# A change to a kernel

A Trainium2 kernel in Tile for eight cores. Each change is traced through the code before it is run; then its result is given, and at the end why.

## The inputs

From the reference program:

~~~python
D_MODEL = 1024
BATCH = 1
SEQ = 512
DEPTH = 1
HEAD_DIM = 64
NSA_HEADS = 8
NSA_KV_GROUPS = 2
NSA_HPG = NSA_HEADS // NSA_KV_GROUPS
CMP_BLOCK = 32
CMP_STRIDE = 16
CMP_HIDDEN = 256
SEL_BLOCK = 64
SEL_TOPK = 16
NSA_WINDOW = 512
Q_BLOCK = 128
FORCE_SCORE = 1e6
DIL_GROUPS = ((128, 1), (512, 4), (2048, 16))
DIL_HPG = 4
DIL_HEADS = DIL_HPG * len(DIL_GROUPS)
DIL_BLOCK = 128
D_FF = -(-8 * D_MODEL // (3 * 256)) * 256
NSA_Q = NSA_HEADS * HEAD_DIM
NSA_KV = 3 * 2 * NSA_KV_GROUPS * HEAD_DIM
NSA_GATE = NSA_HEADS * 3
DIL_QKV = 3 * DIL_HEADS * HEAD_DIM
MERGE_GATE = 2 * D_MODEL
IN_SPLITS = tuple(int(c) for c in np.cumsum([NSA_Q, NSA_KV, NSA_GATE, DIL_QKV]))
D_IN = NSA_Q + NSA_KV + NSA_GATE + DIL_QKV + MERGE_GATE
NSA_OUT = NSA_HEADS * HEAD_DIM
DIL_OUT = DIL_HPG * HEAD_DIM
N_ALIBI = NSA_HEADS + DIL_HEADS
EPS = 1e-6
NEG_INF = -1e30
TINY = 1e-30
kernel_name = "hybrid_nsa_dilated_alibi_trunk"
_drawn_inputs = setup_float32
def setup_float32(seed: int = 0) -> dict:
    key = jax.random.key(0)
    ks = jax.random.split(key, 16)
    def nrm(k, shape, fan):
        return jax.random.normal(k, shape, jnp.float32) * (fan ** -0.5)
    def gain(k, shape):
        return 1.0 + 0.01 * jax.random.normal(k, shape, jnp.float32)
    return {
        "x": jax.random.normal(ks[0], (BATCH, SEQ, D_MODEL), jnp.float32),
        "norm_mix": gain(ks[1], (DEPTH, D_MODEL)),
        "w_in": nrm(ks[2], (DEPTH, D_MODEL, D_IN), D_MODEL),
        "pe_k": 0.1 * jax.random.normal(ks[3], (DEPTH, CMP_BLOCK, HEAD_DIM), jnp.float32),
        "pe_v": 0.1 * jax.random.normal(ks[4], (DEPTH, CMP_BLOCK, HEAD_DIM), jnp.float32),
        "w_ck1": nrm(ks[5], (DEPTH, CMP_BLOCK * HEAD_DIM, CMP_HIDDEN), CMP_BLOCK * HEAD_DIM),
        "w_ck2": nrm(ks[6], (DEPTH, CMP_HIDDEN, HEAD_DIM), CMP_HIDDEN),
        "w_cv1": nrm(ks[7], (DEPTH, CMP_BLOCK * HEAD_DIM, CMP_HIDDEN), CMP_BLOCK * HEAD_DIM),
        "w_cv2": nrm(ks[8], (DEPTH, CMP_HIDDEN, HEAD_DIM), CMP_HIDDEN),
        "w_up_nsa": nrm(ks[9], (DEPTH, NSA_OUT, D_MODEL), NSA_OUT),
        "w_up_dil": nrm(ks[10], (DEPTH, DIL_OUT, D_MODEL), DIL_OUT),
        "w_out": nrm(ks[11], (DEPTH, D_MODEL, D_MODEL), D_MODEL),
        "norm_ffn": gain(ks[12], (DEPTH, D_MODEL)),
        "w_ffn_in": nrm(ks[13], (DEPTH, D_MODEL, 2 * D_FF), D_MODEL),
        "w_ffn_out": nrm(ks[14], (DEPTH, D_FF, D_MODEL), D_FF),
        "norm_final": gain(ks[15], (D_MODEL,)),
    }
def setup_float32(seed=0):
    import zlib
    import numpy as np
    out = dict(_drawn_inputs(seed))
    spreads = {}
    factors = {'norm_mix': 8.0, 'pe_k': 8.0, 'pe_v': 10.514, 'norm_ffn': 33.077, 'norm_final': 32.717}
    for name, (base, spread) in spreads.items():
        noise = np.random.default_rng([zlib.crc32(name.encode()), seed]).standard_normal(out[name].shape)
        drawn = base * np.exp(spread * noise) if base else spread * noise
        out[name] = __import__('jax').numpy.asarray(drawn.astype(out[name].dtype))
    for name, factor in factors.items():
        out[name] = (out[name] * factor).astype(out[name].dtype)
    return out
def setup_inputs():
    return {k: jnp.asarray(v).astype(jnp.bfloat16) for k, v in setup_float32(0).items()}
~~~

## The kernel

This version passes the check below. Parts that the changes do not touch are left out, as marked.

~~~python
import numpy as np
import ml_dtypes
from concourse import mybir
import concourse.bass as bass
from concourse.libnrt import PhysicalAddress, get_dma_mask_from_physical, logical_to_physical_core_id
from concourse.kernels.custom_comms.operand import DstId, remote_transfer
BF = mybir.dt.bfloat16
F16 = mybir.dt.float16
F32 = mybir.dt.float32
ALU = mybir.AluOpType
ACTF = mybir.ActivationFunctionType
AX = mybir.AxisListType
NEG = -1e30
NULL = -1e29
GROUPS = [list(range(8))]
Q, K0, KC, Q0, Q1, Q2, K1, K2, KS, KW = 0, 512, 1024, 1056, 1312, 1568, 1824, 2080, 2336, 2848
QKW, AUGW = 2336, 3360
def input_shard_spec():
    return {}
def _hilo(v):
    hi = v.astype(np.float16)
    lo = (v - hi.astype(np.float64)).astype(np.float16)
    return hi, lo
def _tables():
# ... lines 25 to 29 left out
    def qa(c, off, slope, tt):
        hi, lo = _hilo(-slope * tt)
        aug[c, 0, off:off + len(tt)] = 1
        aug[c, 1, off:off + len(tt)] = 1
        aug[c, 2, off:off + len(tt)] = hi
        aug[c, 3, off:off + len(tt)] = lo
    def ka(c, off, slope, tt):
        hi, lo = _hilo(slope * tt)
        aug[c, 0, off:off + len(tt)] = hi
        aug[c, 1, off:off + len(tt)] = lo
        aug[c, 2, off:off + len(tt)] = 1
        aug[c, 3, off:off + len(tt)] = 1
    posc = np.arange(32) * 16 + 31
    for c in range(8):
        hh, h = c // 2, c % 2
        own = (4 * np.arange(128)[None] + h + 2 * np.arange(2)[:, None]).reshape(-1)
        qa(c, Q, nsa[c], t)
        ka(c, KS, nsa[c], t)
# ... lines 48 to 54 left out
        ka(c, K2, d[2][hh], own)
    m = lambda ok: np.where(ok, 0.0, NEG)
    p = np.arange(128)
    dj = p[:, None] - p[None, :]
    tri = m(dj >= 0)
    tri4 = m((dj >= 0) & (dj % 4 == 0))
    cmN = np.zeros((128, 4, 32))
    for a in range(4):
        cmN[:, a, :] = m((a * 128 + p)[:, None] >= posc[None, :])
    cmN[:, :, 31] = NULL
    cmT = cmN.transpose(2, 1, 0).reshape(32, 512).astype(bf)
    masks = np.concatenate([tri, tri4, tri.T, tri4.T, cmN.reshape(128, 128)], 1).astype(bf)
    dm = np.zeros((2, 128, 514 + 128))
    win = lambda d_: m((d_ >= 0) & (d_ <= 128))
    for h in range(2):
        dm[h, :, 0:514] = win(4 * p[:, None] + h + 2 - np.arange(514)[None, :])
        for r in range(2):
            dm[h, :, 514 + r * 64:578 + r * 64] = win((4 * np.arange(64) + h + 2 * r)[None, :] - p[:, None])
    pair = ((p[:, None] % 64) == (p[None, :] % 64)).astype(np.float32)
    sel = np.zeros((8, 128, 2), np.float32)
    for c in range(8):
        sel[c, :, c % 2] = 1.0
    return (aug.reshape(32, AUGW), masks, dm.astype(bf).reshape(256, -1), pair,
            sel.reshape(1024, 2), np.concatenate([np.eye(128), -np.eye(128)], 1).astype(bf), cmT)
def _p2p(tc, cc, sem, plan):
    for arm in tc.SwitchCoreId([mybir.EngineType.Pool], n=256):
        base = arm.logical - arm.logical % 8
        items = plan(arm.logical % 8)
        per = 16 // len(items)
        taken, sends = 0, []
        for d, dst, src in items:
            pd = logical_to_physical_core_id(base + d, arm.node_id_4, trn_type="TRN2")
            free = get_dma_mask_from_physical(arm.pa.phys, pd) & ~taken
            mask = sum(1 << e for e in [e for e in range(16) if free >> e & 1][:per])
            taken |= mask
            pa = PhysicalAddress.from_phys(pd, node_id=arm.node_id_4)
            sends.append(remote_transfer(dst_ids=[DstId(rid=pa.rid, pnc=pa.pnc)], dma_engine_mask=mask,
                                         remote_sem=sem.sem, src=src, dst=dst))
        cc.remote_dma_fused(sends)
def kernel(tc, ins, outs):
    with tc.manual_schedule():
        _body(tc, ins, outs)
def _body(tc, ins, outs):
    nc = tc.nc
    out = outs[0]
    aug_t, masks_t, dm_t, pair_t, sel_t, id_t, cmT_t = [
        nc.inline_tensor(a, name=f"tb{i}") for i, a in enumerate(_tables())]
    w_in = ins["w_in"][0]
    V, A, P, T, SY = nc.vector, nc.scalar, nc.gpsimd, nc.tensor, nc.sync
    with tc.sbuf_pool(name="sb", bufs=1) as sb, tc.psum_pool(name="ps", bufs=7) as pp:
        cnt = [0]
        def bank(shape, dt=F32):
            cnt[0] += 1
            return pp.tile(shape, dt, name=f"bk{cnt[0]}", tag="bk", bufs=7)
        def st(shape, dt, name, tag=None):
            return sb.tile(shape, dt, name=name, tag=tag or name)
        def mm(o, l, r, s, e):
            T.matmul(o, l, r, start=s, stop=e, skip_group_check=True)
        issued = []
        def ld(dst, src, win=None):
            d = SY.dma_start(out=dst, in_=src)
            issued.append(d.ins)
            if win:
                tc.add_manual_dep(d.ins, issued[-1 - win].name,
                                  mybir.DependencyInfo(mybir.DependencyClass.Sync, mybir.DependencyReason.DATA),
                                  reason="bounded prefetch")
        xt = st([128, 4, 1024], BF, "xt")
        gl = st([16, 128], BF, "gl")
        idb = st([128, 256], BF, "idb")
# ... lines 124 to 129 left out
        pid = SY.partition_id()
# ... lines 131 to 133 left out
        dlv = w_in[:, 1304:3608].rearrange("(k p) (b c) -> p k b c", p=128, c=256)
        def ldw(dst, off, n, win=None):
            ld(dst, w_in[:, bass.ds(off, n)].rearrange("(k p) c -> p k c", p=128), win)
        wA = st([128, 8, 128], BF, "wA")
        wV = st([128, 8, 99], BF, "wV")
        wD = st([128, 8, 6, 64], BF, "wD")
        wD2 = st([128, 8, 2, 64], BF, "wD2")
        wM = st([128, 8, 256], BF, "wM")
        ldw(wA[:, :, 0:64], goff + (mem + mem // 3) * 128, 64)
        ldw(wA[:, :, 64:128], pid * 64, 64)
        ldw(wV[:, :, 0:32], goff + 384 + (mem // 2) * 256 + (mem % 2) * 32, 32)
        ld(wV[:, :, 32:96], dlv[:, :, 6, bass.ds(hoff, 64)])
        ldw(wV[:, :, 96:99], 1280 + pid * 3, 3)
        for b, jj in enumerate((0, 1, 2, 4, 3, 5)):
            ld(wD[:, :, b, :], dlv[:, :, jj, bass.ds(hoff, 64)])
        for b in range(2):
            ld(wD2[:, :, b, :], dlv[:, :, 7 + b, bass.ds(hoff, 64)])
        QK = st([68, QKW], F16, "QK")
        KG = st([68, 2, 512], F16, "KG")
        ld(QK[64:68, :], aug_t[bass.ds(pid * 4, 4), 0:QKW])
        ld(KG[64:68, :, :], aug_t[bass.ds(pid * 4, 4), QKW:AUGW].rearrange("p (b c) -> p b c", b=2))
        dmt = st([128, 642], BF, "dmt")
        ld(dmt[:], dm_t[bass.ds((pid % 2) * 128, 128), :])
        mk = st([128, 384 + 640], BF, "mk")
        ld(mk[:, 384:], masks_t[:])
        wide, dmask, triT, tri4T = mk[:, 0:512], mk[:, 384:640], mk[:, 640:768], mk[:, 768:896]
        ident, nident, cmN = idb[:, 0:128], idb[:, 128:256], mk[:, 896:1024]
        pel = st([8, 128], BF, "pel")
        ld(pel[:, 0:64], ins["pe_k"][0, bass.ds(mem * 8, 8), :])
        ld(pel[:, 64:128], ins["pe_v"][0, bass.ds(mem * 8, 8), :])
        tokm = st([128, 64], F32, "tokm")
        ld(tokm[:], pair_t[:, 0:64])
        selt = st([128, 2], F32, "selt")
        ld(selt[:], sel_t[bass.ds(pid * 128, 128), :])
        ldw(wM[:], 3608 + pid * 256, 256)
        wc = st([128, 8, 256], BF, "wc")
        for i, nm in enumerate(("w_ck1", "w_cv1")):
            ld(wc[i * 64:(i + 1) * 64, :, :],
               ins[nm][0][bass.ds(mem * 512, 512), :].rearrange("(l d) c -> d l c", d=64))
        cmTt = st([32, 512], BF, "cmTt")
        ld(cmTt[:], cmT_t[:])
        cmT = cmTt[:]
        wc2 = st([128, 2, 2, 64], BF, "wc2")
        for i, nm in enumerate(("w_ck2", "w_cv2")):
            ld(wc2[:, i, :, :], ins[nm][0].rearrange("(k p) c -> p k c", p=128))
        W = 3
        wup = st([128, 8, 1024], BF, "wup")
        for q in range(4):
            ld(wup[0:64, 2 * q:2 * q + 2, :], ins["w_up_nsa"][0][q * 128:(q + 1) * 128, :].rearrange("(r p) c -> p r c", p=64), W)
        for q in range(2):
            ld(wup[64:128, 2 * q:2 * q + 2, :], ins["w_up_dil"][0][q * 128:(q + 1) * 128, :].rearrange("(r p) c -> p r c", p=64), W)
        xo = st([128, 512], BF, "xo")
        for hf in range(2):
            ld(xo[hf * 64:(hf + 1) * 64, :], ins["x"][0, bass.ds(pid * 64, 64), hf * 512:(hf + 1) * 512])
        pairm = st([128, 128], F32, "pairm")
        ld(pairm[:], pair_t[:])
        wo = st([128, 8, 1024], BF, "wo")
        for j in range(8):
            ld(wo[:, j, :], ins["w_out"][0][j * 128:(j + 1) * 128, :], W)
        wg = st([128, 8, 2, 352], BF, "wg")
        fv = ins["w_ffn_in"][0].rearrange("(k p) (b c) -> p k b c", p=128, c=2816)
        for q in range(2):
            for b in range(2):
                ld(wg[:, q * 4:q * 4 + 4, b, :], fv[:, q * 4:q * 4 + 4, b, bass.ds(pid * 352, 352)], W)
        wf = st([128, 3, 1024], BF, "wf")
        g3 = st([128, 512], BF, "g3")
        def late_loads(after):
            for kt, n in enumerate((128, 128, 96)):
                ld(wf[0:n, kt, :], ins["w_ffn_out"][0][bass.ds(pid * 352 + kt * 128, n), :])
                tc.add_manual_dep(issued[-1], after.name,
                                  mybir.DependencyInfo(mybir.DependencyClass.Sync, mybir.DependencyReason.DATA),
                                  reason="exchange first")
            for hf in range(2):
                ld(g3[hf * 64:(hf + 1) * 64, :], ins["norm_final"][hf * 512:(hf + 1) * 512].unsqueeze(0).to_broadcast([64, 512]))
        warm = st([1, 2], F32, "warm")
        V.memset(warm[:], 0.0)
        A.activation(warm[:, 1:2], warm[:, 0:1], ACTF.Tanh)
        ones = st([128, 128], BF, "ones")
        V.memset(ones[:], 1.0)
        onesf = st([128, 128], F32, "onesf")
        V.memset(onesf[:], 1.0)
        mhalf = st([128, 1], F32, "mhalf")
        V.memset(mhalf[:], -0.5)
        V.memset(mk[:, 0:384], 0.0)
        vN = st([128, 4, 2, 65], BF, "vN")
# ... lines 219 to 227 left out
        CC = st([128, 528], F16, "CC")
# ... lines 229 to 231 left out
        pwarm = pp.tile([128, 384], F32, name="pwarm", tag="warm", bufs=1)
        def keep_busy(n):
            for _ in range(n):
                mm(pwarm[:], ones[:], mk[:, 0:384], True, True)
# ... lines 236 to 238 left out
        gT = st([128, 16], F32, "gT")
# ... lines 240 to 244 left out
        xs = st([128, 4, 1024], F16, "xs")
        hT = [st([128, 8, 128], F16, f"hT{a}") for a in range(4)]
        hO = st([128, 8, 2, 128], F16, "hO")
        junk = st([128, 1024], BF, "junk")
        junk2 = st([128, 1024], BF, "junk2")
# ... lines 250 to 252 left out
        def norm(a):
            V.tensor_scalar(xs[:, a, :], xt[:, a, :], rr[:, a:a + 1], None, ALU.mult)
            pts[a] = pt = bank([128, 8, 128], F16)
            for k in range(8):
                T.transpose(pt[:, k, :], xs[:, a, k * 128:(k + 1) * 128], id16[:])
        def evac(a, lo, hi):
            V.tensor_tensor(hT[a][:, lo:hi, :], pts[a][:, lo:hi, :], gT[:, lo:hi].unsqueeze(2).to_broadcast([128, hi - lo, 128]), ALU.mult)
        def evac_act(a, lo, hi):
            for k in range(lo, hi):
                A.mul(hT[a][:, k, :], pts[a][:, k, :], gT[:, k:k + 1])
        def ownc(a):
            src = hT[a][:].rearrange("p k (j r h) -> p h k r j", r=2, h=2)[:, bass.ds(par, 1), :, :, :]
            P.tensor_copy(hO[:, :, :, a * 32:(a + 1) * 32], src.rearrange("p a k r j -> p (a k) r j"))
        def projA(a):
            ts = slice(a * 128, (a + 1) * 128)
            for k in range(8):
                mm(pA[:, ts], wA[:, k, :], hT[a][:, k, :], k == 0, k == 7)
            for k in range(8):
                mm(pV[:, a, :], hT[a][:, k, :], wV[:, k, :], k == 0, k == 7)
# ... lines 272 to 305 left out
        VR = st([128, 4, 128], BF, "VR")
        with tc.collective(replica_groups=GROUPS, shared_outs=[CC[:, 0:512], KG[0:64, :, :], VR[:]], sems=3) as cc:
            rk, rv, rp = cc.sems
            passed = cc.remote_sem_update_broadcast(rp).ins
            def kdst(i):
                return (CC[0:64, 0:512], CC[64:128, 0:512], KG[0:64, 0, :], KG[0:64, 1, :])[i]
            _p2p(tc, cc, rk, lambda me: [(me // 4 * 4 + j, kdst(me % 4), ksend[:]) for j in range(4)])
            _p2p(tc, cc, rv, lambda me: [(me // 4 * 4 + j, VR[:, me % 4, :], vsend[:].rearrange("p a c -> p (a c)"))
                                         for j in range(4)])
            cc.wait_inc(rk, 16, acquire=[CC[:, 0:512], KG[0:64, :, :]])
            cc.wait_inc(rp, passed.remote_sem_inc(), acquire=[CC[:, 0:512], KG[0:64, :, :], VR[:]])
            cc.wait_inc(rv, 16, acquire=[VR[:]])
        pDq = bank([128, 2, 256])
        pDk = bank([128, 512])
# ... lines 320 to 322 left out
        def k0_mm(a, k, p0, c0, first, last):
            mm(pDk[p0:p0 + 64, c0:c0 + 128], wD[:, k, 4, :], hT[a][:, k, :], first, last)
# ... lines 325 to 361 left out
        CO = st([128, 8, 31], F16, "CO")
        V.tensor_copy(CO[:], CC[:, bass.ds(vl0, 496)].rearrange("p (n l) -> p l n", l=16)[:, 0:8, :])
        for r, (pa, pb) in enumerate(dil_s):
# ... lines 365 to 370 left out
        gtmp = st([128, 2, 512], F32, "gtmp")
        gsend = st([128, 8, 2, 64], BF, "gsend")
        def gate_bank():
            return bank([128, 512])
        def gate_mm(b, ps, tiles):
            for a in tiles:
                for k in range(8):
                    mm(ps[:, a * 128:(a + 1) * 128], wM[:, k, b * 128:(b + 1) * 128], hT[a][:, k, :], k == 0, k == 7)
        def gate_out(b, ps):
            A.activation(gtmp[:, b, :], ps[:], ACTF.Tanh, scale=0.5)
            P.tensor_scalar(gsend[:, :, b, :], gtmp[:, b, :].rearrange("p (s f) -> p s f", s=8), 0.5, 0.5, ALU.mult, ALU.add)
        mx = st([128, 3, 4], F32, "mx")
        dg = st([128, 3, 4, 128], BF, "dg")
        PT = st([128, 2, 4, 512], BF, "PT")
        oN = []
        def scores(br, tiles):
            for a in tiles:
                n = 128 * (a + 1)
                ps = bank([128, 512])
                mm(ps[:, 0:n], QK[:, Q + a * 128:Q + (a + 1) * 128], KG[:, br - 1, 0:n], True, True)
                V.tensor_tensor_reduce(out=junk[:, 0:n], in0=ps[:, 0:n], in1=wide[:, 384 - 128 * a:512],
                                       scale=1.0, scalar=-3e38, op0=ALU.add, op1=ALU.max,
                                       accum_out=mx[:, br, a:a + 1])
        def diags(br):
            for a in range(4):
                if br == 1:
                    A.mul(dg[:, br, a, :], nident, mx[:, br, a:a + 1])
                else:
                    V.tensor_scalar(dg[:, br, a, :], nident, mx[:, br, a:a + 1], None, ALU.mult)
        def probs(br, kbs):
            ps = bank([128, 512])
            off = 0
            for kb in kbs:
                n = 512 - 128 * kb
                mm(ps[:, off:off + n], KG[:, br - 1, kb * 128:(kb + 1) * 128], QK[:, Q + kb * 128:Q + 512], True, False)
                mm(ps[:, off:off + 128], ident, triT, False, False)
                mm(ps[:, off:off + n], ones[:], dg[:, br, kb:4, :], False, True)
                A.activation(PT[:, br - 1, kb, kb * 128:512], ps[:, off:off + n], ACTF.Exp)
                off += n
        def pvs(br):
            po = bank([128, 4, 65])
            for a in range(4):
                for kb in range(a + 1):
                    mm(po[:, a, :], PT[:, br - 1, kb, a * 128:(a + 1) * 128], vN[:, kb, br - 1, :], kb == 0, kb == a)
            oN.append(po)
# ... lines 416 to 430 left out
        with tc.collective(replica_groups=GROUPS, shared_outs=[hrecv[:]], sems=2) as cc:
            rh, rp = cc.sems
            passed = cc.remote_sem_update_broadcast(rp).ins
            _p2p(tc, cc, rh, lambda me: [(me // 4 * 4 + j, hrecv[:, me % 4, :], hsend[:].rearrange("p b f n -> p (b f n)"))
                                         for j in range(4)])
            cc.wait_inc(rh, 16, acquire=[hrecv[:]])
            cc.wait_inc(rp, passed.remote_sem_inc(), acquire=[hrecv[:]])
        scores(1, (0, 1, 2, 3))
        diags(1)
        P.tensor_copy(vN[:, :, :, 0:64].rearrange("p a b (h c) -> p b h a c", h=2),
                      VR[:].rearrange("p (b h) (a c) -> p b h a c", b=2, a=4))
        pa = bank([128, 4, 2, 64])
        pb = bank([128, 2, 2, 128])
        PD = st([128, 1024], BF, "PD")
# ... lines 445 to 481 left out
        for hf in range(2):
# ... lines 483 to 486 left out
        ps = bank([128, 4, 32])
# ... lines 488 to 514 left out
        PC = st([32, 512], BF, "PC")
# ... lines 516 to 531 left out
        def coef(br, po):
            V.reciprocal(cf[:, br, :], po[:, :, 64])
            V.scalar_tensor_tensor(cf[:, br, :], cf[:, br, :], 1e30, ga[:, :, br], ALU.min, ALU.mult)
        def scaled(br, po, a0, a1):
            V.tensor_tensor(yt[:, br, a0:a1, :], po[:, a0:a1, 0:64],
                            cf[:, br, a0:a1].unsqueeze(2).to_broadcast([128, a1 - a0, 64]), ALU.mult)
# ... lines 538 to 559 left out
        with tc.collective(replica_groups=GROUPS, shared_outs=[yT[:], grecv[:]], sems=2) as cc:
            rg, ry = cc.sems
            i0 = cc.remote_dma_broadcast_einops(grecv[:], gsend[:].rearrange("p s b f -> p s (b f)"),
                                                remote_sem=rg, rearrange="R p S f -> S p R f")
            i1 = cc.remote_dma_broadcast_einops(yT[:], ysrc[:].rearrange("p (s f) -> p s f", s=8),
                                                remote_sem=ry, rearrange="R p S f -> S p R f")
            cc.wait_inc(rg, i0, acquire=[grecv[:]])
            cc.wait_inc(ry, i1, acquire=[yT[:]])
        yD = st([128, 4, 64], BF, "yD")
        ydp = yT[64:128, :, :].rearrange("p (a b) f -> p a b f", b=2)
        d = V.tensor_tensor(yD[64:128, :, :], ydp[:, :, 0, :], ydp[:, :, 1, :], ALU.add)
        late_loads(d.ins)
        gv = grecv[:].rearrange("p r (b f) -> p (r b) f", b=2)
        m1 = st([128, 8, 64], BF, "m1")
        m2 = st([128, 8, 64], BF, "m2")
        mg = st([128, 8, 64], BF, "mg")
        for jh in range(2):
            j4 = slice(jh * 4, jh * 4 + 4)
            ua, ub = bank([128, 4, 64]), bank([128, 4, 64])
            for j in range(4):
                js = slice((jh * 4 + j) * 128, (jh * 4 + j + 1) * 128)
                for r in range(8):
                    mm(ua[:, j, :], wup[0:64, r, js], yT[0:64, r, :], r == 0, r == 7)
                    if r % 2:
                        mm(ub[:, j, :], wup[64:128, r // 2, js], yD[64:128, r // 2, :], r == 1, r == 7)
            V.tensor_tensor(m1[:, j4, :], ua[:], gv[:, jh * 4:jh * 4 + 4, :], ALU.mult)
            V.tensor_tensor(m2[:, j4, :], ub[:], gv[:, 8 + jh * 4:12 + jh * 4, :], ALU.mult)
            V.tensor_tensor(mg[:, j4, :], m1[:, j4, :], m2[:, j4, :], ALU.add)
        x2 = st([128, 512], F32, "x2")
        x2b = st([128, 512], BF, "x2b")
        h2p = [st([128, 4, 64], BF, f"h2p{c}") for c in range(2)]
        hA = [st([128, 8, 256], BF, f"hA{c}") for c in range(2)]
        s2 = st([128, 2], F32, "s2")
        px = [bank([128, 256]), bank([128, 256])]
        def out_mm(c, js):
            for j in js:
                for hf in range(2):
                    o = hf * 512 + c * 256
                    mm(px[c][hf * 64:(hf + 1) * 64, :], mg[:, j, :], wo[:, j, o:o + 256], j == 0, j == 7)
        def flip(c):
            cs = slice(c * 256, (c + 1) * 256)
            V.tensor_tensor(x2b[:, cs], px[c][:], xo[:, cs], ALU.add)
            A.activation(junk2[:, cs], x2b[:, cs], ACTF.Square, accum_out=s2[:, c:c + 1])
            ph2 = bank([128, 2, 128], BF)
            for k in range(2):
                T.transpose(ph2[:, k, :], x2b[:, c * 256 + k * 128:c * 256 + (k + 1) * 128], ident)
            V.tensor_tensor(h2p[c][:].rearrange("p (k h) f -> p k h f", h=2), ph2[:].rearrange("p k (h f) -> p k h f", h=2),
                            gT[:, 8:16].rearrange("p (h k) -> p k h", h=2)[:, 2 * c:2 * c + 2, :].unsqueeze(3).to_broadcast([128, 2, 2, 64]),
                            ALU.mult)
        out_mm(0, range(8))
        out_mm(1, range(4))
        flip(0)
        out_mm(1, range(4, 8))
        flip(1)
        pr = bank([128, 1])
        for c in range(2):
            mm(pr[:], pairm[:], s2[:, c:c + 1], c == 0, c == 1)
        r2 = st([128, 1], F32, "r2")
        V.tensor_scalar(r2[:], pr[:], 1.0 / 1024, 1e-6, ALU.mult, ALU.add)
        keep_busy(4)
        rA = st([128, 8, 64], F32, "rA")
        with tc.collective(replica_groups=GROUPS, shared_outs=[hA[0][:], hA[1][:], rA[:]], sems=3) as cc:
            q0, q1, q2 = cc.sems
            i0 = cc.remote_dma_broadcast_einops(hA[0][:], h2p[0][:].rearrange("p k f -> p (k f)"), remote_sem=q0, repeat="R p f -> S p R f")
            i1 = cc.remote_dma_broadcast_einops(hA[1][:], h2p[1][:].rearrange("p k f -> p (k f)"), remote_sem=q1, repeat="R p f -> S p R f")
            P.tensor_tensor(out=r2[:], in0=r2[:], in1=mhalf[:], op=ALU.pow)
            V.tensor_tensor(x2[:, 0:256], px[0][:], xo[:, 0:256], ALU.add)
            V.tensor_tensor(x2[:, 256:512], px[1][:], xo[:, 256:512], ALU.add)
            dss = st([128, 64], F32, "dss")
            V.tensor_scalar(dss[0:64, :], tokm[0:64, :], r2[0:64, 0:1], None, ALU.mult)
            pr = bank([128, 64])
            mm(pr[:], onesf[0:64, :], dss[0:64, :], True, True)
            r2s = st([128, 64], F32, "r2s")
            V.tensor_copy(r2s[:], pr[:])
            i2 = cc.remote_dma_broadcast_einops(rA[:], r2s[:], remote_sem=q2, repeat="R p f -> S p R f")
            keep_busy(3)
            cc.wait_inc(q0, i0, acquire=[hA[0][:]])
            cc.wait_inc(q1, i1, acquire=[hA[1][:]])
            cc.wait_inc(q2, i2, acquire=[rA[:]])
        A.activation(warm[:, 1:2], warm[:, 0:1], ACTF.Silu)
        rAv = rA[:].rearrange("p r f -> p (r f)")
        aT = st([128, 3, 512], BF, "aT")
        sg = st([128, 3, 512], F32, "sg")
        sizes = (128, 128, 96)
        def ffn_mm(ps, m_, n, b, c):
            for e in range(2):
                for hf in range(2):
                    k = hf * 4 + c * 2 + e
                    s_ = (e * 2 + hf) * 64
                    mm(ps[0:n, :], wg[:, k, b, m_ * 128:m_ * 128 + n], hA[c][:, :, s_:s_ + 64],
                       c == 0 and e == 0 and hf == 0, c == 1 and e == 1 and hf == 1)
        for m_, n in enumerate(sizes):
            pgt, pup = bank([128, 512]), bank([128, 512])
            if m_ == 0:
                ffn_mm(pgt, m_, n, 0, 0)
                ffn_mm(pup, m_, n, 1, 0)
                ffn_mm(pgt, m_, n, 0, 1)
                ffn_mm(pup, m_, n, 1, 1)
            else:
                ffn_mm(pgt, m_, n, 0, 0)
                ffn_mm(pgt, m_, n, 0, 1)
                ffn_mm(pup, m_, n, 1, 0)
                ffn_mm(pup, m_, n, 1, 1)
            V.tensor_tensor(sg[0:n, m_, :], pgt[0:n, :], rAv[0:n, :], ALU.mult)
            A.activation(sg[0:n, m_, :], sg[0:n, m_, :], ACTF.Silu)
            V.tensor_tensor(sg[0:n, m_, :], sg[0:n, m_, :], rAv[0:n, :], ALU.mult)
            V.tensor_tensor(aT[0:n, m_, :], pup[0:n, :], sg[0:n, m_, :], ALU.mult)
        fs = [st([128, 8, 256], BF, f"fs{c}", ("xs", "xt")[c]) for c in range(2)]
        fr = [st([128, 8, 256], BF, f"fr{c}") for c in range(2)]
        x3 = st([128, 512], F32, "x3")
        s3 = st([128, 2], F32, "s3")
        def ffn_out(ps, sp, c, ms):
            for m_ in ms:
                n = sizes[m_]
                for si in range(2):
                    t_ = (sp * 2 + si) * 64
                    for hf in range(2):
                        o = hf * 512 + c * 256
                        mm(ps[hf * 64:(hf + 1) * 64, si, :], aT[0:n, m_, t_:t_ + 64], wf[0:n, m_, o:o + 256],
                           m_ == 0 and si == 0, m_ == 2)
        def fs_out(ps, sp, c):
            dst = fs[c][:, sp * 2:sp * 2 + 2, :]
            if sp % 2:
                A.copy(dst, ps[:])
            else:
                V.tensor_copy(dst, ps[:])
        for c in range(2):
            pss = [bank([128, 2, 256]) for _ in range(2)]
            for sp in range(2):
                ffn_out(pss[sp], sp, c, (0, 1))
            for sp in range(2):
                ffn_out(pss[sp], sp, c, (2,))
                fs_out(pss[sp], sp, c)
            for sp in range(2, 4):
                ps = bank([128, 2, 256])
                ffn_out(ps, sp, c, (0, 1, 2))
                fs_out(ps, sp, c)
        with tc.collective(replica_groups=GROUPS, shared_outs=[fr[0][:], fr[1][:]], sems=2) as cc:
            q0, q1 = cc.sems
            i0 = cc.remote_dma_broadcast_einops(fr[0][:], fs[0][:], remote_sem=q0, rearrange="R p S f -> S p R f")
            i1 = cc.remote_dma_broadcast_einops(fr[1][:], fs[1][:], remote_sem=q1, rearrange="R p S f -> S p R f")
            cc.wait_inc(q0, i0, acquire=[fr[0][:]])
            cc.wait_inc(q1, i1, acquire=[fr[1][:]])
        for c in range(2):
            cs = slice(c * 256, (c + 1) * 256)
            ps = bank([128, 256])
            for r in range(8):
                mm(ps[:], ident, fr[c][:, r, :], r == 0, r == 7)
            if c == 0:
                keep_busy(6)
            V.tensor_tensor(x3[:, cs], ps[:], x2[:, cs], ALU.add)
            A.activation(junk2[:, cs], x3[:, cs], ACTF.Square, accum_out=s3[:, c:c + 1])
        pr = bank([128, 1])
        for c in range(2):
            mm(pr[:], pairm[:], s3[:, c:c + 1], c == 0, c == 1)
        r3 = st([128, 1], F32, "r3")
        V.tensor_scalar(r3[:], pr[:], 1.0 / 1024, 1e-6, ALU.mult, ALU.add)
        V.tensor_tensor(x3[:], x3[:], g3[:], ALU.mult)
        P.tensor_tensor(out=r3[:, 0:1], in0=r3[:, 0:1], in1=mhalf[:], op=ALU.pow)
        yo = st([128, 512], BF, "yo")
        V.tensor_scalar(yo[:], x3[:], r3[:, 0:1], None, ALU.mult)
        ya = st([128, 8, 512], BF, "ya", "wup")
        with tc.collective(replica_groups=GROUPS, shared_outs=[ya[:]], sems=1) as cc:
            (r0,) = cc.sems
            inc = cc.remote_dma_broadcast_einops(ya[:], yo[:], remote_sem=r0, repeat="R p f -> S p R f")
            cc.wait_inc(r0, inc, acquire=[ya[:]])
        for hf, eng in enumerate((SY, A)):
            eng.dma_start(out=out[0, :, hf * 512:(hf + 1) * 512].rearrange("(r t) n -> t r n", r=8),
                          in_=ya[hf * 64:(hf + 1) * 64, :, :])
~~~

## The check

Each version is built for the chip and then run in the instruction-level simulator with its race detector on. The run must end, and the outputs must be finite and agree with the reference within bounds. A version can fail by a data race, a semaphore race, a deadlock, NaN or inf, wrong values, a read of memory that it has not written, or a refusal by the build. The simulator fills memory that was never written with NaN and refuses most reads of bytes that still belong to an earlier tile. Tile gives a tile its slot at its first write; tiles of one tag take their slots in the order in which the code first writes them, while other ready work may be reordered; a deadlock over slots is found when the kernel is built. The race detector takes semaphore waits and drains, with what follows from them, as order. Queue order serves between TensorE's matmuls and transposes, except in the row-tile case below; on another engine it does not order a compute instruction's write after an earlier compute instruction's read, whatever the distance. It also counts as data races, when nothing orders them, two engines on one PSUM bank and 32-partition quadrant, reads included; two matmuls from different row tiles of one tiling mode into one bank and quadrant; and two Pool instructions in which different Q7 cores both read or both write the same 16 partitions, the cores being counted from each operand's start partition. A wait on an engine's compute instruction covers its earlier compute instructions. Most reads of SBUF or PSUM bytes last written under another tensor's name are refused, padding included.

## Change 1, to the kernel above

~~~diff
--- before.py
+++ after.py
@@ -70,7 +70,8 @@
         dm[h, :, 0:514] = win(4 * p[:, None] + h + 2 - np.arange(514)[None, :])
         for r in range(2):
             dm[h, :, 514 + r * 64:578 + r * 64] = win((4 * np.arange(64) + h + 2 * r)[None, :] - p[:, None])
-    pair = ((p[:, None] % 64) == (p[None, :] % 64)).astype(np.float32)
+    same = ((p[:, None] % 32) == (p[None, :] % 32)).astype(np.float32)
+    pair = np.concatenate([same / 1024, same[:, 0:32]], 1)
     sel = np.zeros((8, 128, 2), np.float32)
     for c in range(8):
         sel[c, :, c % 2] = 1.0
@@ -91,6 +92,20 @@
             sends.append(remote_transfer(dst_ids=[DstId(rid=pa.rid, pnc=pa.pnc)], dma_engine_mask=mask,
                                          remote_sem=sem.sem, src=src, dst=dst))
         cc.remote_dma_fused(sends)
+def _gather0(tc, cc, sem, ends, whole):
+    for arm in tc.SwitchCoreId([mybir.EngineType.Pool], n=256):
+        me = arm.logical % 8
+        base = arm.logical - me
+        phys = lambda r: logical_to_physical_core_id(base + r, arm.node_id_4, trn_type="TRN2")
+        to = phys(0)
+        mask = get_dma_mask_from_physical(arm.pa.phys, to)
+        pa = PhysicalAddress.from_phys(to, node_id=arm.node_id_4)
+        dst, src = ends(me)
+        cc.remote_dma_fused([remote_transfer(dst_ids=[DstId(rid=pa.rid, pnc=pa.pnc)], dma_engine_mask=mask,
+                                             remote_sem=sem.sem, src=src, dst=dst)])
+        if me == 0:
+            n = sum(bin(get_dma_mask_from_physical(phys(r), to)).count("1") for r in range(8))
+            cc.wait_inc(sem, n, acquire=[whole])
 def kernel(tc, ins, outs):
     with tc.manual_schedule():
         _body(tc, ins, outs)
@@ -161,8 +176,9 @@
         pel = st([8, 128], BF, "pel")
         ld(pel[:, 0:64], ins["pe_k"][0, bass.ds(mem * 8, 8), :])
         ld(pel[:, 64:128], ins["pe_v"][0, bass.ds(mem * 8, 8), :])
-        tokm = st([128, 64], F32, "tokm")
-        ld(tokm[:], pair_t[:, 0:64])
+        ptab = st([128, 160], F32, "ptab")
+        ld(ptab[:], pair_t[:])
+        pairm, tokm = ptab[:, 0:128], ptab[0:32, 128:160]
         selt = st([128, 2], F32, "selt")
         ld(selt[:], sel_t[bass.ds(pid * 128, 128), :])
         ldw(wM[:], 3608 + pid * 256, 256)
@@ -182,29 +198,28 @@
             ld(wup[0:64, 2 * q:2 * q + 2, :], ins["w_up_nsa"][0][q * 128:(q + 1) * 128, :].rearrange("(r p) c -> p r c", p=64), W)
         for q in range(2):
             ld(wup[64:128, 2 * q:2 * q + 2, :], ins["w_up_dil"][0][q * 128:(q + 1) * 128, :].rearrange("(r p) c -> p r c", p=64), W)
-        xo = st([128, 512], BF, "xo")
-        for hf in range(2):
-            ld(xo[hf * 64:(hf + 1) * 64, :], ins["x"][0, bass.ds(pid * 64, 64), hf * 512:(hf + 1) * 512])
-        pairm = st([128, 128], F32, "pairm")
-        ld(pairm[:], pair_t[:])
         wo = st([128, 8, 1024], BF, "wo")
         for j in range(8):
-            ld(wo[:, j, :], ins["w_out"][0][j * 128:(j + 1) * 128, :], W)
+            ld(wo[:, j, :], ins["w_out"][0][j * 128:(j + 1) * 128, :], 5)
         wg = st([128, 8, 2, 352], BF, "wg")
         fv = ins["w_ffn_in"][0].rearrange("(k p) (b c) -> p k b c", p=128, c=2816)
         for q in range(2):
             for b in range(2):
-                ld(wg[:, q * 4:q * 4 + 4, b, :], fv[:, q * 4:q * 4 + 4, b, bass.ds(pid * 352, 352)], W)
+                ld(wg[:, q * 4:q * 4 + 4, b, :], fv[:, q * 4:q * 4 + 4, b, bass.ds(pid * 352, 352)], 5)
+        xo = st([128, 2, 256], BF, "xo")
+        xov = ins["x"][0, bass.ds(pid * 64, 64), :].rearrange("(h t) (q n) -> q t h n", h=2, q=4)
+        for q in range(4):
+            ld(xo[q * 32:(q + 1) * 32, :, :], xov[q])
         wf = st([128, 3, 1024], BF, "wf")
-        g3 = st([128, 512], BF, "g3")
+        g3 = st([128, 256], BF, "g3")
         def late_loads(after):
             for kt, n in enumerate((128, 128, 96)):
                 ld(wf[0:n, kt, :], ins["w_ffn_out"][0][bass.ds(pid * 352 + kt * 128, n), :])
                 tc.add_manual_dep(issued[-1], after.name,
                                   mybir.DependencyInfo(mybir.DependencyClass.Sync, mybir.DependencyReason.DATA),
                                   reason="exchange first")
-            for hf in range(2):
-                ld(g3[hf * 64:(hf + 1) * 64, :], ins["norm_final"][hf * 512:(hf + 1) * 512].unsqueeze(0).to_broadcast([64, 512]))
+            for q in range(4):
+                ld(g3[q * 32:(q + 1) * 32, :], ins["norm_final"][q * 256:(q + 1) * 256].unsqueeze(0).to_broadcast([32, 256]))
         warm = st([1, 2], F32, "warm")
         V.memset(warm[:], 0.0)
         A.activation(warm[:, 1:2], warm[:, 0:1], ACTF.Tanh)
@@ -585,144 +600,164 @@
             V.tensor_tensor(m1[:, j4, :], ua[:], gv[:, jh * 4:jh * 4 + 4, :], ALU.mult)
             V.tensor_tensor(m2[:, j4, :], ub[:], gv[:, 8 + jh * 4:12 + jh * 4, :], ALU.mult)
             V.tensor_tensor(mg[:, j4, :], m1[:, j4, :], m2[:, j4, :], ALU.add)
-        x2 = st([128, 512], F32, "x2")
-        x2b = st([128, 512], BF, "x2b")
-        h2p = [st([128, 4, 64], BF, f"h2p{c}") for c in range(2)]
-        hA = [st([128, 8, 256], BF, f"hA{c}") for c in range(2)]
+        x2b = st([128, 2, 256], BF, "x2b")
+        x2l = st([128, 2, 256], BF, "x2l")
+        x2 = st([128, 2, 256], F32, "x2")
+        h2p = [st([128, 256], BF, f"h2p{c}") for c in range(2)]
+        hA = [st([128, 8, 256], BF, f"hA{c}", ("wM", "wc")[c]) for c in range(2)]
+        rA = [st([128, 8, 32], F32, f"rA{c}") for c in range(2)]
         s2 = st([128, 2], F32, "s2")
+        r2 = st([128, 2], F32, "r2")
+        dss = st([32, 2, 32], F32, "dss")
+        r2s = st([128, 2, 32], F32, "r2s")
         px = [bank([128, 256]), bank([128, 256])]
+        def quarters(o, l, rhs, s_, e_):
+            for q in range(4):
+                T.matmul(o[q * 32:(q + 1) * 32, :], l, rhs[:, q * 256:(q + 1) * 256], start=s_, stop=e_,
+                         skip_group_check=True, tile_position=(0, q * 32))
         def out_mm(c, js):
             for j in js:
-                for hf in range(2):
-                    o = hf * 512 + c * 256
-                    mm(px[c][hf * 64:(hf + 1) * 64, :], mg[:, j, :], wo[:, j, o:o + 256], j == 0, j == 7)
+                quarters(px[c], mg[:, j, c * 32:(c + 1) * 32], wo[:, j, :], j == 0, j == 7)
+        def rms(s_col, r_col):
+            pr = bank([128, 1])
+            mm(pr[:], pairm, s_col, True, True)
+            V.tensor_scalar(r_col, pr[:], 1e-6, None, ALU.add)
+            P.tensor_tensor(out=r_col, in0=r_col, in1=mhalf[:], op=ALU.pow)
         def flip(c):
-            cs = slice(c * 256, (c + 1) * 256)
-            V.tensor_tensor(x2b[:, cs], px[c][:], xo[:, cs], ALU.add)
-            A.activation(junk2[:, cs], x2b[:, cs], ACTF.Square, accum_out=s2[:, c:c + 1])
-            ph2 = bank([128, 2, 128], BF)
+            V.tensor_tensor(x2b[:, c, :], px[c][:], xo[:, c, :], ALU.add)
+            A.activation(junk2[:, 0:256], x2b[:, c, :], ACTF.Square, accum_out=s2[:, c:c + 1])
+            ph2 = bank([128, 2, 4, 32], BF)
             for k in range(2):
-                T.transpose(ph2[:, k, :], x2b[:, c * 256 + k * 128:c * 256 + (k + 1) * 128], ident)
-            V.tensor_tensor(h2p[c][:].rearrange("p (k h) f -> p k h f", h=2), ph2[:].rearrange("p k (h f) -> p k h f", h=2),
-                            gT[:, 8:16].rearrange("p (h k) -> p k h", h=2)[:, 2 * c:2 * c + 2, :].unsqueeze(3).to_broadcast([128, 2, 2, 64]),
-                            ALU.mult)
-        out_mm(0, range(8))
+                T.transpose(ph2[:, k, :, :], x2b[:, c, k * 128:(k + 1) * 128], ident)
+            V.tensor_tensor(h2p[c][:].rearrange("p (k q t) -> p k q t", k=2, q=4), ph2[:],
+                            gT[:, 8:16].rearrange("p (q k) -> p k q", k=2).unsqueeze(3).to_broadcast([128, 2, 4, 32]), ALU.mult)
+        def scales(c):
+            V.tensor_scalar(dss[:, c, :], tokm, r2[0:32, c:c + 1], None, ALU.mult)
+            pr = bank([128, 32])
+            mm(pr[:], onesf[0:32, :], dss[:, c, :], True, True)
+            V.tensor_copy(r2s[:, c, :], pr[:])
+        out_mm(0, range(4))
         out_mm(1, range(4))
+        out_mm(0, range(4, 8))
+        out_mm(1, range(4, 6))
         flip(0)
-        out_mm(1, range(4, 8))
+        out_mm(1, range(6, 8))
         flip(1)
-        pr = bank([128, 1])
+        aT = [st([128, 3, 256], BF, f"aT{c}") for c in range(2)]
+        wx = st([128, 8, 192], BF, "wx")
+        with tc.collective(replica_groups=GROUPS, shared_outs=[hA[0][:], hA[1][:], rA[0][:], rA[1][:]], sems=4) as cc:
+            qs = cc.sems
+            bc = lambda dst, src, q: cc.remote_dma_broadcast_einops(dst, src, remote_sem=q, repeat="R p f -> S p R f")
+            i0 = bc(hA[0][:], h2p[0][:], qs[0])
+            rms(s2[:, 0:1], r2[:, 0:1])
+            i1 = bc(hA[1][:], h2p[1][:], qs[1])
+            scales(0)
+            i2 = bc(rA[0][:], r2s[:, 0, :], qs[2])
+            rms(s2[:, 1:2], r2[:, 1:2])
+            scales(1)
+            i3 = bc(rA[1][:], r2s[:, 1, :], qs[3])
+            cc.wait_inc(qs[0], i0, acquire=[hA[0][:]])
+            cc.wait_inc(qs[1], i1, acquire=[hA[1][:]])
+            cc.wait_inc(qs[2], i2, acquire=[rA[0][:]])
+            cc.wait_inc(qs[3], i3, acquire=[rA[1][:]])
+        A.activation(warm[:, 1:2], warm[:, 0:1], ACTF.Silu)
+        for b in range(2):
+            P.tensor_copy(wx[:, :, b * 64:(b + 1) * 64], wg[:, :, b, 256:320])
+        for b in range(2):
+            P.tensor_copy(wx[:, :, 128 + b * 32:160 + b * 32], wg[:, :, b, 320:352])
+        V.tensor_tensor(x2[:, 0, :], px[0][:], xo[:, 0, :], ALU.add)
+        V.tensor_tensor(x2[:, 1, :], px[1][:], xo[:, 1, :], ALU.add)
+        V.tensor_tensor(x2l[:], x2[:], x2b[:], ALU.subtract)
+        gua = st([128, 4, 2, 256], F32, "gu", "PT")
+        gu = [[gua[:, c * 2 + m, :, :] for m in range(2)] for c in range(2)]
+        gv2 = [st([128, 256], F32, f"gv{c}") for c in range(2)]
+        gw = st([128, 256], F32, "gw")
+        rv = [rA[c][:].rearrange("p r f -> p (r f)") for c in range(2)]
+        tok = lambda c, k: hA[c][:].rearrange("p r (k q t) -> p k q r t", k=2, q=4)[:, k % 2, k // 2, :, :]
+        def ffn_in(c):
+            for m_ in range(2):
+                ps = bank([128, 2, 256])
+                for b in range(2):
+                    for k in range(8):
+                        mm(ps[:, b, :], wg[:, k, b, m_ * 128:(m_ + 1) * 128], tok(c, k), k == 0, k == 7)
+                g = gu[c][m_]
+                for b in range(2):
+                    V.tensor_tensor(g[:, b, :], ps[:, b, :], rv[c], ALU.mult)
+                    if b == 0:
+                        A.activation(g[:, 0, :], g[:, 0, :], ACTF.Silu)
+                V.tensor_tensor(aT[c][:, m_, :], g[:, 0, :], g[:, 1, :], ALU.mult)
+            ps = bank([128, 256])
+            for k in range(8):
+                mm(ps[:], wx[:, k, 0:128], tok(c, k), k == 0, k == 7)
+            g = gv2[c]
+            V.tensor_tensor(g[:], ps[:], rv[c], ALU.mult)
+            gs = gu[c][0][64:128, 0, :]
+            A.activation(gs, g[0:64, :], ACTF.Silu)
+            V.tensor_tensor(aT[c][0:64, 2, :], gs, g[64:128, :], ALU.mult)
+        ffn_in(0)
+        ffn_in(1)
+        ps = bank([128, 256])
+        for k in range(8):
+            for c in range(2):
+                mm(ps[c * 64:(c + 1) * 64, :], wx[:, k, 128:192], tok(c, k), k == 0, k == 7)
         for c in range(2):
-            mm(pr[:], pairm[:], s2[:, c:c + 1], c == 0, c == 1)
-        r2 = st([128, 1], F32, "r2")
-        V.tensor_scalar(r2[:], pr[:], 1.0 / 1024, 1e-6, ALU.mult, ALU.add)
-        keep_busy(4)
-        rA = st([128, 8, 64], F32, "rA")
-        with tc.collective(replica_groups=GROUPS, shared_outs=[hA[0][:], hA[1][:], rA[:]], sems=3) as cc:
-            q0, q1, q2 = cc.sems
-            i0 = cc.remote_dma_broadcast_einops(hA[0][:], h2p[0][:].rearrange("p k f -> p (k f)"), remote_sem=q0, repeat="R p f -> S p R f")
-            i1 = cc.remote_dma_broadcast_einops(hA[1][:], h2p[1][:].rearrange("p k f -> p (k f)"), remote_sem=q1, repeat="R p f -> S p R f")
-            P.tensor_tensor(out=r2[:], in0=r2[:], in1=mhalf[:], op=ALU.pow)
-            V.tensor_tensor(x2[:, 0:256], px[0][:], xo[:, 0:256], ALU.add)
-            V.tensor_tensor(x2[:, 256:512], px[1][:], xo[:, 256:512], ALU.add)
-            dss = st([128, 64], F32, "dss")
-            V.tensor_scalar(dss[0:64, :], tokm[0:64, :], r2[0:64, 0:1], None, ALU.mult)
-            pr = bank([128, 64])
-            mm(pr[:], onesf[0:64, :], dss[0:64, :], True, True)
-            r2s = st([128, 64], F32, "r2s")
-            V.tensor_copy(r2s[:], pr[:])
-            i2 = cc.remote_dma_broadcast_einops(rA[:], r2s[:], remote_sem=q2, repeat="R p f -> S p R f")
-            keep_busy(3)
-            cc.wait_inc(q0, i0, acquire=[hA[0][:]])
-            cc.wait_inc(q1, i1, acquire=[hA[1][:]])
-            cc.wait_inc(q2, i2, acquire=[rA[:]])
-        A.activation(warm[:, 1:2], warm[:, 0:1], ACTF.Silu)
-        rAv = rA[:].rearrange("p r f -> p (r f)")
-        aT = st([128, 3, 512], BF, "aT")
-        sg = st([128, 3, 512], F32, "sg")
+            o = c * 64
+            V.tensor_tensor(gw[o:o + 64, :], ps[o:o + 64, :], rv[c][o:o + 64, :], ALU.mult)
+            gs = gu[c][1][o + 32:o + 64, 0, :]
+            A.activation(gs, gw[o:o + 32, :], ACTF.Silu)
+            V.tensor_tensor(aT[c][64:96, 2, :], gs, gw[o + 32:o + 64, :], ALU.mult)
+        fs = [st([128, 8, 256], BF, f"fs{c}", ("xs", "xt")[c]) for c in range(2)]
+        fr = [st([128, 8, 256], BF, f"fr{c}", ("hO", "gtmp")[c]) for c in range(2)]
+        ya = [st([128, 8, 256], BF, f"ya{c}", ("wup", "wo")[c]) for c in range(2)]
+        for c in range(2):
+            P.memset(ya[c][:], 0.0)
+        x3 = st([128, 2, 256], F32, "x3")
+        s3 = st([128, 2], F32, "s3")
+        r3 = st([128, 2], F32, "r3")
+        yo = st([128, 2, 256], BF, "yo")
         sizes = (128, 128, 96)
-        def ffn_mm(ps, m_, n, b, c):
-            for e in range(2):
-                for hf in range(2):
-                    k = hf * 4 + c * 2 + e
-                    s_ = (e * 2 + hf) * 64
-                    mm(ps[0:n, :], wg[:, k, b, m_ * 128:m_ * 128 + n], hA[c][:, :, s_:s_ + 64],
-                       c == 0 and e == 0 and hf == 0, c == 1 and e == 1 and hf == 1)
-        for m_, n in enumerate(sizes):
-            pgt, pup = bank([128, 512]), bank([128, 512])
-            if m_ == 0:
-                ffn_mm(pgt, m_, n, 0, 0)
-                ffn_mm(pup, m_, n, 1, 0)
-                ffn_mm(pgt, m_, n, 0, 1)
-                ffn_mm(pup, m_, n, 1, 1)
-            else:
-                ffn_mm(pgt, m_, n, 0, 0)
-                ffn_mm(pgt, m_, n, 0, 1)
-                ffn_mm(pup, m_, n, 1, 0)
-                ffn_mm(pup, m_, n, 1, 1)
-            V.tensor_tensor(sg[0:n, m_, :], pgt[0:n, :], rAv[0:n, :], ALU.mult)
-            A.activation(sg[0:n, m_, :], sg[0:n, m_, :], ACTF.Silu)
-            V.tensor_tensor(sg[0:n, m_, :], sg[0:n, m_, :], rAv[0:n, :], ALU.mult)
-            V.tensor_tensor(aT[0:n, m_, :], pup[0:n, :], sg[0:n, m_, :], ALU.mult)
-        fs = [st([128, 8, 256], BF, f"fs{c}", ("xs", "xt")[c]) for c in range(2)]
-        fr = [st([128, 8, 256], BF, f"fr{c}") for c in range(2)]
-        x3 = st([128, 512], F32, "x3")
-        s3 = st([128, 2], F32, "s3")
-        def ffn_out(ps, sp, c, ms):
-            for m_ in ms:
-                n = sizes[m_]
-                for si in range(2):
-                    t_ = (sp * 2 + si) * 64
-                    for hf in range(2):
-                        o = hf * 512 + c * 256
-                        mm(ps[hf * 64:(hf + 1) * 64, si, :], aT[0:n, m_, t_:t_ + 64], wf[0:n, m_, o:o + 256],
-                           m_ == 0 and si == 0, m_ == 2)
-        def fs_out(ps, sp, c):
-            dst = fs[c][:, sp * 2:sp * 2 + 2, :]
-            if sp % 2:
-                A.copy(dst, ps[:])
-            else:
-                V.tensor_copy(dst, ps[:])
-        for c in range(2):
-            pss = [bank([128, 2, 256]) for _ in range(2)]
-            for sp in range(2):
-                ffn_out(pss[sp], sp, c, (0, 1))
-            for sp in range(2):
-                ffn_out(pss[sp], sp, c, (2,))
-                fs_out(pss[sp], sp, c)
-            for sp in range(2, 4):
-                ps = bank([128, 2, 256])
-                ffn_out(ps, sp, c, (0, 1, 2))
-                fs_out(ps, sp, c)
-        with tc.collective(replica_groups=GROUPS, shared_outs=[fr[0][:], fr[1][:]], sems=2) as cc:
-            q0, q1 = cc.sems
-            i0 = cc.remote_dma_broadcast_einops(fr[0][:], fs[0][:], remote_sem=q0, rearrange="R p S f -> S p R f")
-            i1 = cc.remote_dma_broadcast_einops(fr[1][:], fs[1][:], remote_sem=q1, rearrange="R p S f -> S p R f")
-            cc.wait_inc(q0, i0, acquire=[fr[0][:]])
-            cc.wait_inc(q1, i1, acquire=[fr[1][:]])
-        for c in range(2):
-            cs = slice(c * 256, (c + 1) * 256)
-            ps = bank([128, 256])
-            for r in range(8):
-                mm(ps[:], ident, fr[c][:, r, :], r == 0, r == 7)
-            if c == 0:
-                keep_busy(6)
-            V.tensor_tensor(x3[:, cs], ps[:], x2[:, cs], ALU.add)
-            A.activation(junk2[:, cs], x3[:, cs], ACTF.Square, accum_out=s3[:, c:c + 1])
-        pr = bank([128, 1])
-        for c in range(2):
-            mm(pr[:], pairm[:], s3[:, c:c + 1], c == 0, c == 1)
-        r3 = st([128, 1], F32, "r3")
-        V.tensor_scalar(r3[:], pr[:], 1.0 / 1024, 1e-6, ALU.mult, ALU.add)
-        V.tensor_tensor(x3[:], x3[:], g3[:], ALU.mult)
-        P.tensor_tensor(out=r3[:, 0:1], in0=r3[:, 0:1], in1=mhalf[:], op=ALU.pow)
-        yo = st([128, 512], BF, "yo")
-        V.tensor_scalar(yo[:], x3[:], r3[:, 0:1], None, ALU.mult)
-        ya = st([128, 8, 512], BF, "ya", "wup")
-        with tc.collective(replica_groups=GROUPS, shared_outs=[ya[:]], sems=1) as cc:
-            (r0,) = cc.sems
-            inc = cc.remote_dma_broadcast_einops(ya[:], yo[:], remote_sem=r0, repeat="R p f -> S p R f")
-            cc.wait_inc(r0, inc, acquire=[ya[:]])
-        for hf, eng in enumerate((SY, A)):
-            eng.dma_start(out=out[0, :, hf * 512:(hf + 1) * 512].rearrange("(r t) n -> t r n", r=8),
-                          in_=ya[hf * 64:(hf + 1) * 64, :, :])
+        def ffn_out(c):
+            pss = [bank([128, 2, 256]) for _ in range(4)]
+            for ms in ((0, 1), (2,)):
+                for dp in range(4):
+                    for m_ in ms:
+                        n = sizes[m_]
+                        for e in range(2):
+                            t_ = (dp * 2 + e) * 32
+                            quarters(pss[dp][:, e, :], aT[c][0:n, m_, t_:t_ + 32], wf[0:n, m_, :], m_ == 0 and e == 0, m_ == 2)
+                    if ms == (2,):
+                        dst = fs[c][:, dp * 2:dp * 2 + 2, :]
+                        if dp % 2:
+                            A.copy(dst, pss[dp][:])
+                        else:
+                            V.tensor_copy(dst, pss[dp][:])
+        outv = out[0].rearrange("(r h t) (q n) -> h q t r n", r=8, h=2, q=4)
+        with tc.collective(replica_groups=GROUPS, shared_outs=[fr[0][:], fr[1][:], ya[0][:], ya[1][:]], sems=4) as cc:
+            qs = cc.sems
+            ps3 = []
+            def final(c):
+                A.activation(junk2[:, 0:256], ps3[c][:], ACTF.Square, accum_out=s3[:, c:c + 1])
+                V.tensor_tensor(x3[:, c, :], ps3[c][:], g3[:], ALU.mult)
+                rms(s3[:, c:c + 1], r3[:, c:c + 1])
+                V.tensor_scalar(yo[:, c, :], x3[:, c, :], r3[:, c:c + 1], None, ALU.mult)
+                _gather0(tc, cc, qs[2 + c], lambda me: (ya[c][:, me, :], yo[:, c, :]), ya[c][:])
+                for q in range(4):
+                    eng = A if c and q % 2 else SY
+                    eng.dma_start(out=outv[c][q], in_=ya[c][q * 32:(q + 1) * 32, :, :])
+            def total(c):
+                ps = bank([128, 256])
+                mm(ps[:], ident, x2b[:, c, :], True, False)
+                mm(ps[:], ident, x2l[:, c, :], False, False)
+                for r in range(8):
+                    mm(ps[:], ident, fr[c][:, r, :], False, r == 7)
+                ps3.append(ps)
+            inc = []
+            for c in range(2):
+                ffn_out(c)
+                inc.append(cc.remote_dma_broadcast_einops(fr[c][:], fs[c][:], remote_sem=qs[c], rearrange="R p S f -> S p R f"))
+            for c in range(2):
+                cc.wait_inc(qs[c], inc[c], acquire=[fr[c][:]])
+                total(c)
+                if c == 0:
+                    keep_busy(4)
+                final(c)
~~~

### Trace

1. The hunks, in order.
 - `_tables`: `pair` becomes [128,160], `same/1024` beside `same[:, 0:32]`, period 32.
 - `_gather0` is new: one remote send per core to core 0; only the `me == 0` arm waits.
 - Loads: `ptab` replaces `tokm`/`pairm`; `xo` becomes [128,2,256] and moves after `wg`; windows go 3 to 5; `g3` is [128,256].
 - Tail: the layout becomes partition = q*32+t, with token half c. Among the new or changed tiles are `x2l`, `hA` (tags wM, wc), `rA`, `wx`, `gua` (tag PT), `gv2`, `gw`, `fr` (tags hO, gtmp) and `ya` (tags wup, wo). There are two collectives of four semaphores each, and `keep_busy` calls are removed.
 - Part of `_tables` is left out, but the altered `pair` lines are printed.

2. Do the tables match their use? `pairm = ptab[:, 0:128]` sums the four partitions of equal p%32 and divides by 1024. `s2[:, c]` holds a sum over 256 features per (q,t), so `mm(pr[:], pairm, s_col, True, True)` gives the mean over 1024, and `1e-6` is added next. `tokm = ptab[0:32, 128:160]` is the 32x32 identity. `dss[:, c, :]` is therefore diag(r2), and `onesf[0:32, :]` times it puts r2[t] in every row. One load writes all of `ptab`. The numbers are right.

3. Windows: at `wo` j=0, `issued[-1 - 5]` is five loads back, and well over five precede it. `late_loads` still takes `issued[-1]` right after its own `ld`. `xo` now sits behind waits that only need earlier loads on the same queue, so no cycle forms. `xov[q]` is [t,h,n] with 32x2x256 elements, equal to `xo[q*32:(q+1)*32]`. `g3` row q*32+t holds norm_final[q*256+n].

4. `quarters`: for q=0, o[0:32] takes rhs columns 0:256 at `tile_position=(0, 0)`; for q=3, o[96:128] takes 768:1024 at (0, 96). The Trainium skill says that the column tile is the output's start partition, one of 0/32/64/96, and the row comes from the operand start, here 0. They agree, also for K=96 at m_=2. In `out_mm` each quadrant of `px[c]` sees start at j=0 and stop at j=7. The token slice c*32 of `mg` matches `xo[:, c, :]`. All four writes share row tile 0 and lie in different quadrants, so row tiles do not conflict.

5. `ffn_out` accumulation: bank [128,2,256] fills 2 KiB. At m_=0, e=0 the start clears the bits of the bank on quadrant q. At e=1 there is no start, so clear bits give an overwrite. At m_=1 and 2 both halves add. Does another start fall in that bank between? The other dp values use other banks, so none does. Values hold.

6. `flip`: the transpose of x2b[:, c, k*128:...] gives ph2[:, k, q, t]. `h2p` is (k q t), and the gain index is q*2+k. `tok(c, k)` picks k%2 and k//2, so for k=5 it takes kk=1, q=2, which is feature 2*256+128 = 640 = 5*128. Its order (r t) matches `rv[c]`, r*32+t. The output of the transpose is written with split free dims; it is the same contiguous 128 columns, two-byte elements in an even unit-step run, which the skill's pair rule permits.

7. `ffn_in`: one bank holds b=0 and b=1, and b=1's start clears bits while b=0's group is already complete; data stay. The third tile: wx columns 0:64 are gate 256:320 and 64:128 up 256:320, so ps rows split the same way. `gs = gu[c][0][64:128, 0, :]` is read with `g[64:128, :]`, both starting at 64, so the two SBUF inputs share a quadrant. Result goes to aT[0:64, 2]. The remainder: wx 128:160 gate, 160:192 up, c=0 on partitions 0:64 and c=1 on 64:128, disjoint quadrants. For c=1, ACT reads gw[64:96] and writes 96:128, and the product with gw[96:128] goes to aT[1][64:96]. wf's third tile has the rows 256..351 in that order. The overwritten `gu` bytes have had their V reader earlier in the code, and Tile tracks that. Every aT row that `n`=96 reads is written.

8. Slots: wM and wc are 8*256*2 = 4096 bytes, as is `hA`. hO is 8*2*128*2 = 4096 and gtmp 2*512*4 = 4096, equal to `fr`. PT is 2*4*512*2 = 8192 and `gua` 4*2*256*4 = 8192. `ya` at 4096 fits wup and wo. All earlier readers come before in the code. SBUF shrinks overall: sg, separate hA and separate fr go.

9. PSUM banks: seven. `px` holds two until `x2`; flip, rms and scales use short-lived ones. `ffn_out(0)` takes four, and `ffn_out(1)` needs four while some of the first are being evacuated by V or A, which need nothing later. `total` holds one through `final`. No slot cycle. In `final`, ACT and V both read `ps3[c]`: a collision if nothing orders them. Tile serializes any same-bank pair of two engines within a tensor, so this is ordered.

10. Pool order in the FFN-input collective: i0, pow of column 0, i1, i2 after `scales(0)`, pow of column 1, i3, waits. The V, T and ACT work that each needs is earlier in code. In the last: both fr broadcasts, wait qs[0], pow, gather 0, and on core 0 the wait for eight senders, then wait qs[1]. Can a sender depend on core 0 passing that wait? A sender needs `fr[0]`, and core 0 issued both fs broadcasts before. No hang.

11. The count of `_gather0`: in `_p2p`, four senders with four engines each meet `wait_inc(rk, 16`, so one increment per engine in the mask. `n` adds the popcounts of the very masks that the senders use, self included. Core 0 alone waits, so `qs[2]` and `qs[3]` each have one wait that needs all increments; no partial meeting.

12. Can a remote write to core 0's `ya` land before its memset or before wup's last reader? `P.memset(ya[c][:], 0.0)` precedes the collective that lists `ya` in shared_outs. A sender also needs its fr data from core 0, whose broadcast follows the memset on Pool's queue. Pool program order alone does not complete the memset, so the ready signal for shared_outs must carry it; that is how earlier collectives with reused slots (`ya` on wup) stood. On cores 1 to 7 the output DMA reads memset zeros: written, finite, under the same name.

13. Those cores write zeros into their own `out`, whereas before each wrote the full result. Whether the comparison takes core 0 alone is not printed; the name and the memset fit a gather whose result lives on rank 0. This stays an open risk for F.

14. Output mapping: `"(r h t) (q n) -> h q t r n"` gives token r*64+c*32+t, matching pid*64+c*32+t. The residual is `x2b` plus `x2l`, hi and lo of px+xo, added through `ident` in one group: start on the first, stop at r=7. The pow operands on Pool all start at partition 0.

15. Weighing: no certain fault was found. The riskiest new access is the output DMA's read of `ya[c]` on core 0, closed by `cc.wait_inc(sem, n, acquire=[whole])` inside the arm; the risks left are that arm-local wait and the zeros on the other cores. The forecast is a pass.

Verdict before the run: it passes the check (chance of passing: 70 in 100).

### Result

The version passed the check.

## Why change 1 passed

A near version read memory that it had not written, or went out of bounds:

~~~text
concourse.bass_interp.WorkerFailure: Worker process crashed during simulation: 2 (exit code 1), 3 (exit code 1), 4 (exit code 1), 5 (exit code 1), 6 (exit code 1), 7 (exit code 1), 8 (exit code 1)
Worker 2 raised RuntimeError: Attempt to read data for sbuf tensor ya0_2039 (id: 111) accessed memory that's potentially conflicting with
- wup_156 (line 125, id: 24)
(The other workers' errors are in this exception's `raised`, and on stderr.)
~~~

From that version to this one:

~~~diff
--- before.py
+++ after.py
@@ -710,4 +710,6 @@
         fr = [st([128, 8, 256], BF, f"fr{c}", ("hO", "gtmp")[c]) for c in range(2)]
         ya = [st([128, 8, 256], BF, f"ya{c}", ("wup", "wo")[c]) for c in range(2)]
+        for c in range(2):
+            P.memset(ya[c][:], 0.0)
         x3 = st([128, 2, 256], F32, "x3")
         s3 = st([128, 2], F32, "s3")
~~~

The easiest place to break is the output DMA on cores 1 to 7. `_gather0` sends every core's `yo` to `to = phys(0)`, so only core 0's `ya[c]` receives data, yet `eng.dma_start(... in_=ya[c][q * 32:(q + 1) * 32, :, :])` stands outside the arms and runs on every core. `ya` takes the slots of `wup` and `wo`, so without a local write those bytes still belong to the weights.

The near version shows this. It differs only by `for c in range(2): P.memset(ya[c][:], 0.0)`, and workers 2 to 8 crashed; the one error printed, worker 2's, is a read of `ya0_2039` over `wup_156`. Worker 1 is not listed; it is likely core 0. `ya1` over `wo` is likely the same case, not named. The rule is the simulator's, stated in the check: most reads of bytes last written under another tensor's name are refused.

On core 0 the arm's `cc.wait_inc(sem, n, acquire=[whole])` only declares a count, and the later reads of `ya[c]` wait for it. The join pads the other arms' totals to the largest. Here `n` sums the same masks that the senders use. The memset precedes the collective that lists `ya` in `shared_outs`.

On a chip. No chip run of this version is shown, and a pass in the simulator leaves that open.

The trace in hindsight. The forecast was right. Step 12 decided it: "the output DMA reads memset zeros: written, finite, under the same name" rests on the `P.memset` line, and the version without that line failed.

Step 10 is false in "on core 0 the wait for eight senders, then wait qs[1]": here `wait_inc` executes nothing on Pool and holds later uses of `acquire=` buffers, so that hang could not arise there. The other waits that step 10 lists in Pool's order are no Pool work either. Step 1 errs in the same way in "only the `me == 0` arm waits"; its "`keep_busy` calls are removed" is also too broad, since a `keep_busy(4)` stands between `total(c)` and `final(c)`. Step 11 is false in "Core 0 alone waits": the join pads the other arms, so the DMA after it waits on every core.

Step 12's "the ready signal for shared_outs must carry it" was a guess; the pass agrees but does not prove it. Step 15 ranked core 0's read riskiest, while the near version failed in seven of the eight workers, likely the other cores. Step 13's doubt is settled: zeros on cores 1 to 7 do not fail the check.

To carry over. When a broadcast becomes a gather to one core, check on every other core who writes the destination before a read that still runs there, above all when its tag reuses another tensor's slot.
